# A change to a kernel

A Trainium2 kernel in Tile. Each change is traced through the code before it is run; then its result is given, and at the end why.

## The inputs

From the reference program:

~~~python
D_MODEL = 1024
BATCH = 1
SEQ = 256
DEPTH = 1
MEM_LEN = 256
HEAD_DIM = 64
LRU_WIDTH = D_MODEL // 2
LRU_BLOCKS = 8
LRU_BLOCK_W = LRU_WIDTH // LRU_BLOCKS
CONV_W = 4
LRU_C = 8.0
MOBA_HEADS = 4
MOBA_WIDTH = MOBA_HEADS * HEAD_DIM
MOBA_BLOCK = 256
MOBA_TOPK = 3
Q_CHUNK = 128
MEM_HEADS = 4
MEM_WIDTH = MEM_HEADS * HEAD_DIM
MIX_WIDTH = LRU_WIDTH + MOBA_WIDTH + MEM_WIDTH
IN_WIDTH = 2 * LRU_WIDTH + 3 * MOBA_WIDTH + MEM_WIDTH
D_FF = ((8 * D_MODEL // 3 + 127) // 128) * 128
NORM_EPS = 1e-6
DEPTH_2 = 2
CHUNK = 64
Q_BLOCK = 128
EPS = 1e-6
MAX_OFFSET = 4096
HG_HEADS = 4
HG_DK = 128
HG_DV = 128
HG_WIDTH = HG_HEADS * HG_DV
MLA_HEADS = 8
MLA_NOPE = 64
MLA_ROPE = 32
MLA_V = 64
MLA_Q_LORA = 384
MLA_KV_LORA = 256
MLA_DQK = MLA_NOPE + MLA_ROPE
MLA_WIDTH = MLA_HEADS * MLA_V
ROPE_BASE = 10000.0
N_EXPERTS = 16
N_GROUPS = 4
EXPERTS_PER_GROUP = N_EXPERTS // N_GROUPS
TOPK_GROUPS = 1
TOP_K = 2
D_EXPERT = 512
IN_COLS = int(sum(IN_SIZES))
_drawn_inputs = setup_inputs
def setup_inputs(seed=0):
    out = dict(first_inputs(seed))
    for name, value in second_inputs(seed + 1).items():
        if name != "x":
            out[name + "_2"] = value
    return out
def setup_inputs(seed=0):
    import zlib
    import numpy as np
    out = dict(_drawn_inputs(seed))
    spreads = {}
    factors = {'ffn1_norm': 3.167,
     'mix_norm': 4.784,
     'mem_norm': 8.0,
     'lru_a_b': 27.211,
     'lru_x_b': 21.348,
     'moba_q_norm': 6.528,
     'moba_k_norm': 4.124,
     'mem_q_norm': 5.165,
     'mem_k_norm': 8.0,
     'ffn2_norm': 3.191,
     'norm1_g_2': 4.068,
     'hg_lb_logits_2': 4.631,
     'hg_norm_g_2': 29.069,
     'q_norm_g_2': 21.704,
     'kv_norm_g_2': 19.268,
     'final_g_2': 8.724,
     'lru_conv_b': 3.359,
     'norm2_g_2': 8.0,
     'router_bias_2': 8.0}
    for name, (base, spread) in spreads.items():
        noise = np.random.default_rng([zlib.crc32(name.encode()), seed]).standard_normal(out[name].shape)
        drawn = base * np.exp(spread * noise) if base else spread * noise
        out[name] = __import__('jax').numpy.asarray(drawn.astype(out[name].dtype))
    for name, factor in factors.items():
        out[name] = (out[name] * factor).astype(out[name].dtype)
    return out
~~~

## The kernel

This version passes the check below. Parts that the changes do not touch are left out, as marked.

~~~python
import math
from contextlib import ExitStack, contextmanager
import numpy as np
import concourse.bacc as bacc
import concourse.bass as bass
import concourse.tile as tile
from concourse import mybir
from concourse.bass_utils import run_bass_kernel_spmd
F32 = mybir.dt.float32
F32R = mybir.dt.float32r
I32 = mybir.dt.int32
U8 = mybir.dt.uint8
AF = mybir.ActivationFunctionType
ALU = mybir.AluOpType
AX = mybir.AxisListType
ENG = mybir.EngineType
P = 128
S = 256
D = 1024
KD = 8
# ... lines 21 to 33 left out
ADA1 = tuple(range(3, 12)) + tuple(range(13, 16))
ADA2 = tuple(range(0, 20))
ADA_TM = (tuple(range(8)), tuple(range(8)))
# ... lines 37 to 48 left out
def _plan():
# ... lines 50 to 59 left out
    def ffn(pref, slots):
        wi, wo = pref + "_w_in", pref + "_w_out"
        for j in range(NFF + 2):
            if j < NFF:
                add(wi, 2048, lambda z, j=j: np.concatenate(
# ... lines 65 to 88 left out
    for l in range(2):
        def wi(key, c0, n, slots=(), l=l):
# ... lines 91 to 95 left out
        for h in range(2):
            def pk(z, h=h, l=l):
                w = z["w_in_2"][l]
                return _tok(np.concatenate([w[:, 2048:2432], w[:, 2688:2720]], axis=1), 4 * h, 4, 0, 416)
# ... lines 100 to 103 left out
        add("kvup", 2048, lambda z, l=l: np.concatenate(
# ... lines 105 to 126 left out
def _cols(v):
    v = np.asarray(v).reshape(-1)
    return v.reshape(-1, P).T
_SM = {}
def _smalls(z):
    dup = lambda v: np.concatenate([v.reshape(-1), v.reshape(-1)])
    parts = [
# ... lines 134 to 144 left out
        ("mem_q", _cols(dup(z["mem_q_norm"]))),
        ("mem_k", _cols(dup(z["mem_k_norm"]))),
        ("c", _cols(z["c_2"])),
        ("ada_b", _cols(z["ada_b_2"])),
        ("norm1_g", _cols(z["norm1_g_2"])),
        ("lb", _cols(z["hg_lb_logits_2"])),
        ("hg_norm", _cols(z["hg_norm_g_2"])),
        ("q_norm", _cols(z["q_norm_g_2"])),
        ("kv_norm", _cols(z["kv_norm_g_2"])),
        ("norm2_g", _cols(z["norm2_g_2"])),
        ("final_g", _cols(z["final_g_2"])),
        ("w_router", _tok(z["w_router_2"], 0, 8, 0, NE)),
        ("r_bias", np.broadcast_to(z["router_bias_2"].reshape(1, NE), (P, NE))),
    ]
    off = 0
    for n, a in parts:
        _SM[n] = (off, a.shape[1])
        off += a.shape[1]
    return np.ascontiguousarray(np.concatenate([a for _, a in parts], axis=1))
_CO = {}
def _consts():
    t = np.arange(P)
    iota = np.broadcast_to(np.arange(1, 257, dtype=np.float32), (P, 256))
    tri = (t[:, None] < t[None, :]).astype(np.float32)
    i4 = np.arange(4)
# ... lines 170 to 180 stand in the diff
        off += a.shape[1]
    return np.ascontiguousarray(np.concatenate([a for _, a in parts], axis=1).astype(np.float32))
# ... lines 183 to 191 stand in the diff
    t = np.arange(P)[None, :]
    out = np.zeros((P, len(LEVELS), P), np.float32)
    for i, m in enumerate(LEVELS):
        if m == 0:
            out[:, i] = s == t
        else:
            out[:, i] = (s // (2 * m) == t // (2 * m)) & (s % (2 * m) < m) & (t % (2 * m) >= m)
    return out.reshape(P, -1)
def _alibi():
    slopes = 2.0 ** (-8.0 * np.arange(1, 5) / 4)
    t = np.arange(S).reshape(2, P)
    s = np.arange(S)
    d = t.transpose(1, 0)[:, :, None, None] - s[None, None, None, :]
    b = np.where(d >= 0, -slopes[None, None, :, None] * d, NEG)
    return np.ascontiguousarray(b.astype(np.float32).reshape(P, -1))
def _lru_w(z):
    out = np.zeros((P, 2, 4, P), np.float32)
    for i, n in enumerate(("lru_a_w", "lru_x_w")):
        w = z[n][0]
        for ct in range(4):
            out[:64, i, ct, :64] = w[2 * ct]
            out[64:, i, ct, 64:] = w[2 * ct + 1]
    return out.reshape(P, -1)
def _actT(a):
    return np.ascontiguousarray(a.reshape(S, KD, P).transpose(2, 1, 0).reshape(P, -1))
def layout(z):
    w = np.zeros((len(PLAN), P, CW), np.float32)
    for i, (_, width, fn) in enumerate(PLAN):
        w[i, :, :width] = fn(z)
    return {
# ... lines 222 to 229 left out
        "pos": np.ascontiguousarray(z["positions_2"].astype(np.int32).reshape(2, P).T),
    }
class K:
    def __init__(self, tc, es, ins, out, stop=None):
        self.tc, self.nc, self.es, self.d, self.out, self.stop = tc, tc.nc, es, ins, out, stop
# ... lines 235 to 238 left out
        self.tmp = es.enter_context(tc.tile_pool(name="tmp", bufs=3))
# ... lines 240 to 245 left out
        self.sorted = {i + k for i in firsts for k in range(12 * FIXED, 12 * NPAIR)}
        self.tiles = {}
        self.base = {"pool": self.wr, "free": NBASE, "limit": len(PLAN)}
        self.xs = []
        self.owner = {}
        self.held = []
# ... lines 252 to 260 left out
    def uid(self, s):
        self.n += 1
        return f"{s}_{self.n}"
# ... lines 264 to 266 left out
    def acc(self):
        t = self.ps.tile([P, 512], F32, name=self.uid("acc"), tag="acc")
        return t
# ... lines 270 to 272 left out
    def pump(self, n=len(PLAN)):
        while self.issued < min(len(PLAN), n):
# ... lines 275 to 278 left out
            for x in self.xs:
# ... lines 280 to 303 left out
    def extra(self, pool, n, keys, cut=0):
# ... lines 305 to 309 left out
        self.xs.append({"pool": pool, "free": n, "limit": i - cut})
        self.pump()
    def extra_end(self):
        for i in self.tiles:
            assert self.owner[i] is self.base
        self.xs = []
# ... lines 316 to 322 left out
    def release(self, n=1, at=0):
        for _ in range(n):
            self.owner[self.held.pop(at)]["free"] += 1
            self.pump()
    def split(self, ap, n, wu=False):
        pool = self.wu if wu else self.ws
        hi = pool.tile([P, 512 if wu else 1024], F32R, name=self.uid("whi"), tag="whi")
        lo = pool.tile([P, 512 if wu else 1024], F32R, name=self.uid("wlo"), tag="wlo")
        m = n if wu else n // self.cuts
        for i in range(n // m):
            c = slice(i * m, (i + 1) * m)
            a = self.nc.scalar.activation(hi[:, c], ap[:, c], AF.Copy)
            d = self.nc.vector.tensor_tensor(lo[:, c], ap[:, c], hi[:, c].bitcast(F32), ALU.subtract)
        self.split_ins = a, d
        return hi, lo
# ... lines 338 to 344 left out
        self.release(at=len(self.held) - 1)
# ... lines 346 to 351 left out
    def rsqrt(self, y, m, n):
        v = self.nc.vector
        w = [P, n]
        tags = ("t1", "t1") if n == S else (f"rsi{n}", f"rst{n}")
        nb = 3 if n == S else 1
        ti = self.tmp.tile(w, I32, name=self.uid("rsi"), tag=tags[0], bufs=nb)
        t = self.tmp.tile(w, F32, name=self.uid("rst"), tag=tags[1], bufs=nb)
# ... lines 359 to 364 left out
    def squares(self, src):
        nc = self.nc
        a = self.tmp.tile([P, S], F32, name=self.uid("sqa"), tag="nm", bufs=1)
        for k in range(KD):
            sq = a if k == 0 else self.tmp.tile([P, S], F32, name=self.uid("sqk"), tag="t1", bufs=3)
# ... lines 370 to 379 left out
    def norm_tok(self, srcs, n):
# ... lines 381 to 387 left out
        dg = self.tmp.tile([P, S], F32, name=self.uid("dg"), tag="nm", bufs=1)
# ... lines 389 to 392 left out
    def sum_tok(self, ps, sq, first, last):
        for tt in range(2):
            i = self.nc.tensor.matmul(ps[:, tt:tt + 1], lhsT=sq[:, tt * P:(tt + 1) * P], rhs=self.ones[:, 0:1],
                                      start=first and tt == 0, stop=last and tt == 1)
# ... lines 397 to 402 left out
    def normed(self, src, g, sh=None, pool=None, tags=("nh", "nl"), r=None):
        nc = self.nc
        r = self.norm_chan(src) if r is None else r
        tp = pool or self.tmp
# ... lines 407 to 409 left out
        for k in range(KD):
            t = tp.tile([P, S], F32, name=self.uid("nt"), tag="t1", bufs=3)
# ... lines 412 to 434 left out
        self.release(at=len(self.held) - 1)
# ... lines 436 to 453 left out
    def ffn(self, pref, gname, slots, hooks={}):
# ... lines 455 to 463 left out
        r = self.tmp.tile([P, S], F32, name=self.uid("r"), tag="nr", bufs=1)
        accs = [self.acc() for _ in range(4)]
        pss, hs = {}, {}
        def w_in(j, ab):
            hi, lo = pss[j][1][ab]
            for k in range(KD):
                c = slice(k * P, (k + 1) * P)
                self.mm3(pss[j][0][:, ab * S:(ab + 1) * S], (hi[:, c], lo[:, c]), (nh[:, k], nl[:, k]),
                         k == 0, k == KD - 1)
        def act(j):
            ps = pss.pop(j)[0]
            sg = self.tmp.tile([P, S], F32, name=self.uid("sg"), tag="t1")
# ... lines 476 to 478 left out
            h = self.tmp.tile([P, S], F32, name=self.uid("h"), tag="t1")
# ... lines 480 to 484 left out
        for j in range(NFF + 2):
# ... lines 486 to 498 left out
            if j >= 2:
                jj = j - 2
                if jj % 2 == 0:
                    wo = self.get(pref + "_w_out")
                    hi, lo = self.split(wo[:, :1024], 1024)
                else:
                    hi, lo = self.split(wo[:, 1024:], 1024)
# ... lines 506 to 508 left out
                for o in range(KD):
                    c = slice(o * P, (o + 1) * P)
                    self.mm3(accs[o // 2][:, (o % 2) * S:(o % 2 + 1) * S], (hi[:, c], lo[:, c]), (hh, hl),
# ... lines 512 to 520 left out
        for b in range(4):
            xs = self.xT[:, 2 * b:2 * b + 2, :].rearrange("p a b -> p (a b)")
            nc.vector.scalar_tensor_tensor(xs, accs[b], 0.5, xs, ALU.mult, ALU.add)
# ... lines 524 to 526 left out
    def co(self, n):
        o, w = _CO[n]
        return self.cot[:, o:o + w]
    def hl_out(self, hi, lo, src, n):
        self.nc.scalar.activation(hi, src, AF.Copy)
        self.nc.vector.tensor_tensor(lo, src, hi.bitcast(F32), ALU.subtract)
    def headnorm(self, pss, n, dsts):
# ... lines 534 to 536 left out
        for i in range(2):
            sq = self.tmp.tile([P, 512], F32, name=self.uid("sq"), tag="sq", bufs=3)
            nc.scalar.activation(sq[:, :n], pss[i], AF.Square)
            nc.vector.tensor_reduce(m[:, i * nh:(i + 1) * nh], sq[:, :n].rearrange("p (a b) -> p a b", b=64),
                                    AX.X, ALU.add)
# ... lines 542 to 547 left out
    def attn_core(self, ps, nk, vl, yh, yl, bias=None):
# ... lines 549 to 558 left out
        v.tensor_reduce(nmax, src, AX.X, ALU.max, negate=True)
# ... lines 560 to 576 left out
    def attention(self, qpad, kT, v, yh, yl, bias):
        for p in range(2):
            for tt in range(2):
                nk = 128 if (bias is not None and tt == 0) else 256
                ps = self.acc()
# ... lines 582 to 588 left out
    def tok_proj(self, keys, nh, nl, w=512, then=None):
        pss = [self.mm() for _ in range(2)]
        n = 1024 // w
        k = 0
        for key in keys:
            for hi, lo in self.take(key, (n * w, n * w)):
                for k2 in range(n):
                    for tt in range(2):
                        t = slice(tt * P, (tt + 1) * P)
                        c = slice(k2 * w, (k2 + 1) * w)
                        self.mm3(pss[tt][:, :w], (nh[:, k, t], nl[:, k, t]), (hi[:, c], lo[:, c]), k == 0, k == KD - 1)
# ... lines 600 to 603 left out
    def heads(self, pss, n, sinks):
        nc = self.nc
        nrm = [self.at.tile([P, 512], F32, name=self.uid("qkn"), tag="qkn", bufs=2) for _ in range(2)]
        self.headnorm(pss, n, [t[:, :n] for t in nrm])
        for tt in range(2):
            t = slice(tt * P, (tt + 1) * P)
            pt = self.acc()
# ... lines 611 to 620 left out
    def mix_block(self):
# ... lines 622 to 643 left out
        for ct in range(4):
            ps = self.acc()
# ... lines 646 to 649 left out
        for ct in range(4):
            last = nc.scalar.activation(th[:, ct], av[:, ct], AF.Tanh, scale=self.sp8[:, ct:ct + 1])
        with self.tc.issue_after(last.ins):
# ... lines 653 to 681 left out
        accs = [self.mm() for _ in range(4)]
        op = lambda o: accs[o // 2][:, (o % 2) * S:(o % 2 + 1) * S]
        for k in range(4):
            if k % 2 == 0:
                pc = self.take("w_out")
            hi, lo = pc[k % 2]
            for o in range(KD):
                c = slice(o * P, (o + 1) * P)
                self.mm3(op(o), (hi[:, c], lo[:, c]), (mh[:, k], ml[:, k]), k == 0 and o % 2 == 0, False)
        for c in range(2):
            pc = self.take("w_out")
            for o4 in range(4):
                o = 4 * c + o4
                for k in range(4):
                    hi, lo = pc[k // 2]
                    w = slice((k % 2) * 512 + o4 * P, (k % 2) * 512 + (o4 + 1) * P)
                    self.mm3(op(o), (hi[:, w], lo[:, w]), (ah[:, k], al[:, k]), False, k == 3 and o % 2 == 1)
                if o % 2 == 1:
                    xs = self.xT[:, o - 1:o + 1, :].rearrange("p a b -> p (a b)")
                    v.tensor_tensor(xs, accs[o // 2], xs, ALU.add)
# ... lines 702 to 715 left out
    def lru_consts(self):
# ... lines 717 to 729 left out
        pw = self.small(4)
        v.memset(pw, 2.0 / 19)
        for n in (17, 15, 13, 11, 9, 7, 5, 3, 1):
            v.tensor_tensor(pw, pw, t, ALU.mult)
            v.tensor_scalar(pw, pw, 2.0 / n, None, ALU.add)
        v.tensor_tensor(pw, pw, s, ALU.mult)
        v.tensor_scalar(sp, lam, -1.0, 0.0, ALU.mult, ALU.max)
        v.tensor_tensor(sp, sp, pw, ALU.add)
# ... lines 738 to 742 left out
    def rope_consts(self):
# ... lines 744 to 753 left out
        for tt in range(2):
            v.tensor_scalar(a3[:, tt], self.co("inv"), pf[:, tt:tt + 1], None, ALU.mult)
        c1 = 6.28125
        c2 = float(np.float32(np.round((2 * PI - c1) * 2 ** 21) / 2 ** 21))
        c3 = float(np.float32(2 * PI - c1 - c2))
# ... lines 759 to 763 left out
        lim = float(np.nextafter(np.float32(PI), np.float32(0)))
# ... lines 765 to 797 left out
        t = self.pg.tile([P, n], dt, name=self.uid("pg"), tag="pg")
        return t
    def chan_out(self, key, nchunk, nh, nl, sink, nct=2, kt=KD):
        per = 1024 // (kt * P)
        for c in range(nchunk):
            pc = self.take(key)
            ct = 0
            for q in range(2):
                hi, lo = pc[q]
                for u in range(per):
                    if ct % 2 == 0:
                        ps = self.mm()
                    for k in range(kt):
                        o = (u * kt + k) * P
                        self.mm3(ps[:, (ct % 2) * S:(ct % 2 + 1) * S], (hi[:, o:o + P], lo[:, o:o + P]),
# ... lines 813 to 816 left out
    def hgrn_level(self, m, li, q, kk, b, s03, s13):
# ... lines 818 to 853 left out
        if m == 128:
            ps = self.acc()
# ... lines 856 to 860 left out
        for j in range(2):
            t = slice(j * P, (j + 1) * P)
            ps = self.acc()
# ... lines 864 to 873 left out
    def gates_f(self, G, sh):
# ... lines 875 to 879 left out
        uh, ul = [[self.late.tile([P, 1032], F32R, name=self.uid("lp"), tag="lp") for _ in range(2)] for _ in range(2)]
        at = lambda u, k: u[k // 4][:, (k % 4) * W:(k % 4 + 1) * W]
# ... lines 882 to 899 left out
        r = self.tmp.tile([P, S], F32, name=self.uid("r"), tag="nr", bufs=1)
        out = []
        for c in range(2):
            if c:
                with self.tc.issue_after(ih.ins), self.tc.issue_after(il.ins):
                    pc = self.take("hf")
            pss = [self.acc() for _ in range(2)]
# ... lines 907 to 917 left out
    def token_mix(self, l, then):
# ... lines 919 to 927 left out
        for ct, ps in enumerate(fps):
            t = self.tmp.tile([P, S], F32, name=self.uid("ft"), tag="t1")
# ... lines 930 to 936 left out
        cin = [self.page() for _ in range(2)]
# ... lines 938 to 945 left out
        for i, (nm, o0, nk, gn) in enumerate(segs):
            w = nk * P
            for tt in range(2):
                a = 2 * i + tt
                sq = self.tmp.tile([P, 512], F32, name=self.uid("sq"), tag="sq", bufs=3)
# ... lines 951 to 954 left out
        for i, (nm, o0, nk, gn) in enumerate(segs):
            w = nk * P
            ch, cl = [self.ga.tile([P, 1024], F32R, name=self.uid("ga"), tag="ga") for _ in range(2)]
            ch3 = ch[:, :nk * S].rearrange("p (k t) -> p k t", k=nk)
            cl3 = cl[:, :nk * S].rearrange("p (k t) -> p k t", k=nk)
            for tt in range(2):
# ... lines 961 to 963 left out
                pt = self.acc()
# ... lines 965 to 975 left out
        for h in range(4):
            c = slice(h * S, (h + 1) * S)
            v.tensor_tensor_scan(b[:, c], self.co("seg"), b[:, c], 0.0, ALU.mult, ALU.add)
        def rope(dst, src, cos, sin, nhd):
# ... lines 980 to 982 left out
            for o, c1, c2, op in ((0, cs, sn, ALU.subtract), (16, sn, cs, ALU.add)):
                t1, t2 = self.small(64), self.small(64)
                t13 = t1[:, :nhd * 16].rearrange("p (a b) -> p a b", b=16)
# ... lines 986 to 989 left out
        mq = [late() for _ in range(2)]
        mkk = [self.page() for _ in range(2)]
        mv = self.page()
        mv3 = mv[:, :].rearrange("p (t n) -> p t n", t=2)
        for h in range(2):
            pc = self.take("qup", (384, 384, 384), wu=True)
            for tt in range(2):
                t = slice(tt * P, (tt + 1) * P)
                ps = self.acc()
                for k in range(3):
                    hi, lo = pc[k]
                    self.mm3(ps[:, :384], (cT["q"][0][:, k, t], cT["q"][1][:, k, t]),
                             (hi[:, :384], lo[:, :384]), k == 0, k == 2)
# ... lines 1003 to 1007 left out
        for h in range(2):
            for tt in range(2):
                t = slice(tt * P, (tt + 1) * P)
                k3 = mkk[tt][:, :768].rearrange("p (h c) -> p h c", h=8)
                ps = self.acc()
# ... lines 1013 to 1024 left out
        def sink_q(ct, ps):
            t = self.tmp.tile([P, 512], F32, name=self.uid("sq"), tag="sq", bufs=3)
# ... lines 1027 to 1029 left out
        qT = [self.page() for _ in range(2)]
        kT = [self.page() for _ in range(2)]
        for hp in range(4):
            for dst, srcs in ((qT, mq), (kT, mkk)):
                pt = self.acc()
# ... lines 1035 to 1045 left out
        def mla_step(hp, tt):
            nk = P * (tt + 1)
            ps = self.acc()
# ... lines 1049 to 1062 left out
        pss = [self.mm() for _ in range(2)]
        k = 0
        for h in range(2):
            for hi, lo in self.take("hi"):
                for k2 in range(2):
                    for tt in range(2):
                        t = slice(tt * P, (tt + 1) * P)
                        c = slice(k2 * 512, (k2 + 1) * 512)
                        self.mm3(pss[tt], (nh[:, k, t], nl[:, k, t]), (hi[:, c], lo[:, c]), k == 0, k == KD - 1)
# ... lines 1072 to 1075 left out
        def sink_g(ct, ps):
            t = self.tmp.tile([P, 512], F32, name=self.uid("sq"), tag="sq", bufs=3)
# ... lines 1078 to 1083 left out
        pts = [self.acc() for _ in range(2)]
        ops = [self.acc() for _ in range(2)]
        m, r = self.small(8), self.small(8)
        for tt in range(2):
# ... lines 1088 to 1095 left out
            sq = self.tmp.tile([P, 512], F32, name=self.uid("sq"), tag="sq", bufs=3)
            nc.scalar.activation(sq, ps, AF.Square)
            v.tensor_reduce(m[:, 4 * tt:4 * tt + 4], sq[:, :].rearrange("p (a b) -> p a b", a=4), AX.X, ALU.add)
# ... lines 1099 to 1116 left out
        ga = [self.ga.tile([P, 1024], F32, name=self.uid("ga"), tag="ga") for _ in range(4)]
        for c in range(8):
            def sink_gates(_, ps, c=c):
# ... lines 1120 to 1143 left out
    def token_out(self, l, gh, gl_):
        self.route_pre(l)
        for c in range(4):
            pc = self.take("w_out_2")
            for u in range(2):
                hi, lo = pc[u]
                o = 2 * c + u
                ps = self.mm()
                for k in range(KD):
                    w = slice(k * P, (k + 1) * P)
                    self.mm3(ps[:, :S], (hi[:, w], lo[:, w]), (gh[:, k], gl_[:, k]), k == 0, k == KD - 1)
# ... lines 1155 to 1157 left out
    def route_w(self, l):
# ... lines 1159 to 1165 left out
        ws = self.tmp.tile([P, KD, NE], F32, name=self.uid("ww"), tag="t1")
# ... lines 1167 to 1172 left out
    def route_pre(self, l):
# ... lines 1174 to 1176 left out
        self.sqa = self.tmp.tile([P, S], F32, name=self.uid("sqa"), tag="nm", bufs=1)
    def route_sums(self, k):
        nc = self.nc
        sq = self.sqa if k == 0 else self.tmp.tile([P, S], F32, name=self.uid("sqk"), tag="t1")
# ... lines 1181 to 1184 left out
    def route(self, l):
# ... lines 1186 to 1199 left out
        pts = [[None] * 2 for _ in range(2)]
        with self.tc.issue_after(i.ins):
            logits((7,))
            lt = self.tmp.tile([P, S], F32, name=self.uid("lt"), tag="t1")
# ... lines 1204 to 1207 left out
            for g in range(2):
                for tt, t in tts:
                    pts[tt][g] = self.acc()
# ... lines 1211 to 1218 left out
        v.tensor_reduce(v3(lg, 2), lp[:, :S].rearrange("p (t g c) -> p t c g", t=2, g=4)[:, :, 0:NE], AX.X, ALU.add)
# ... lines 1220 to 1231 left out
        v.tensor_reduce(gs, p8, AX.X, ALU.max)
        def rank(src, n):
# ... lines 1234 to 1242 left out
            cnt = self.small(4 * n)
            v.tensor_reduce(cnt, gt[:, :].rearrange("p (a b) -> p a b", b=4), AX.X, ALU.add)
            return cnt
        cg = rank(gs, 2)
        ce = rank(bi, 8)
# ... lines 1248 to 1253 left out
        mm(ps[:, 0:32], lhsT=self.co("tri"), rhs=mask, start=True, stop=False)
# ... lines 1255 to 1262 left out
        cnt = self.small(8)
        v.tensor_reduce(cnt, pc[:, 0:16].rearrange("p (a b) -> p a b", a=8), AX.X, ALU.max)
        cnti = self.rt.tile([P, FIXED], I32, name=self.uid("cnti"), tag="cnti")
        v.tensor_copy(cnti, cnt[:, 0:FIXED])
# ... lines 1267 to 1269 left out
        v.tensor_reduce(den, v3(comb, 2), AX.X, ALU.add)
# ... lines 1271 to 1274 left out
        for g in range(2):
            for tt in range(2):
                c = slice(g * 512, (g + 1) * 512)
                with self.tc.issue_after(isg.ins):
                    nc.scalar.activation(h2h[:, tt, c], pts[tt][g], AF.Copy, scale=r[:, tt:tt + 1])
                with self.tc.issue_after(im.ins if g == 0 else ipq.ins):
# ... lines 1281 to 1283 left out
        self.sort(cnt, comb)
    def sort(self, cnt, comb):
        v = self.nc.vector
        n = NDYN
        w0 = self.taken
        t = lambda w, nm, dt=F32: self.rt.tile([P, w], dt, name=self.uid(nm), tag=nm)
        sq = lambda x: x[:, :].rearrange("p (i j) -> p i j", i=n)
        c = cnt[:, FIXED:NPAIR]
        a, b = c.unsqueeze(1).to_broadcast([P, n, n]), c.unsqueeze(2).to_broadcast([P, n, n])
        gt, ge, tm = t(n * n, "ogt"), t(n * n, "oge"), t(2 * n * n, "otm")
        v.tensor_tensor(sq(gt), a, b, ALU.is_gt)
        v.tensor_tensor(sq(ge), a, b, ALU.is_ge)
        v.copy_predicated(gt, self.ahd, ge)
        rk = t(n, "ork")
        v.tensor_reduce(rk, sq(gt), AX.X, ALU.add)
        io = self.co("iota")[:, 0:n]
        v.tensor_tensor(sq(ge), rk[:, :].unsqueeze(1).to_broadcast([P, n, n]),
                        self.co("rank").unsqueeze(2).to_broadcast([P, n, n]), ALU.is_equal)
        pick = sq(ge)
        out = []
        for src, nm in ((self.posm, "posp"), (comb, "comp")):
            dst = t(32, nm)
            for tt in range(2):
                o = tt * 16
                v.tensor_copy(dst[:, o:o + 2 * FIXED], src[:, o:o + 2 * FIXED])
                tm4 = tm[:, :].rearrange("p (q e j) -> p q e j", q=n, e=2)
                dims = [P, n, 2, n]
                e2 = src[:, o + 2 * FIXED:o + 16].rearrange("p (j e) -> p e j", e=2)
                v.tensor_tensor(tm4, e2.unsqueeze(1).to_broadcast(dims), pick.unsqueeze(2).to_broadcast(dims), ALU.mult)
# ... lines 1313 to 1326 stand in the diff
            for i in range(12):
                self.dyn[w0 + 12 * (FIXED + q) + i] = r + i
    def count(self, p, engs):
        src = self.cnti[0:1, p:p + 1] if p < FIXED else self.srti[0:1, p - FIXED:p - FIXED + 1]
        return self.nc.values_load(src, engines=engs, min_val=0, max_val=S)
    def onehot(self, q):
        pm = self.rt.tile([P, 2, 256], F32R, name=self.uid("pq"), tag="pq")
        for tt in range(2):
            i = self.nc.vector.tensor_tensor(
                pm[:, tt].rearrange("p (e c) -> p e c", e=4),
                self.co("iota")[:, 0:64].unsqueeze(1).to_broadcast([P, 4, 64]),
                self.posm[:, tt * 16 + 4 * q:tt * 16 + 4 * q + 4].unsqueeze(2).to_broadcast([P, 4, 64]), ALU.is_equal)
        return pm, i
    def gather(self, pm):
        nc = self.nc
        v = nc.vector
        xe = [self.page() for _ in range(2)]
        for b in range(4):
            ps = self.acc()
            for i in range(2):
                k = 2 * b + i
                for n, (tt, hh) in enumerate((tt, hh) for tt in range(2) for hh in self.h2):
                    nc.tensor.matmul(ps[:, i * S:(i + 1) * S], lhsT=hh[:, tt, k * P:(k + 1) * P], rhs=pm[:, tt],
                                     start=(n == 0), stop=(n == 3))
            for i in range(2):
# ... lines 1352 to 1359 left out
    def chain(self, last, i):
        if last is not None:
            self.tc.add_manual_dep(i.ins, last.ins.name, mybir.DependencyInfo(
                mybir.DependencyClass.NoSync, mybir.DependencyReason.DATA), reason="order")
        return i
    def weigh(self, pw, p, lo, step=0):
        dims = [P, 2, 2, 32]
        io = self.co("iota")[:, lo:lo + 32].unsqueeze(1).unsqueeze(1).to_broadcast(dims)
        if step:
            io = self.co("iota")[:, lo:lo + 64].rearrange("p (h c) -> p h c", h=2).unsqueeze(1).to_broadcast(dims)
        for tt in range(2):
            c = slice(tt * 16 + 2 * p, tt * 16 + 2 * p + 2)
            b4 = lambda t: t[:, c].unsqueeze(2).unsqueeze(3).to_broadcast(dims)
            p4 = pw[:, tt].rearrange("p (e h c) -> p e h c", e=2, h=2)
            self.nc.vector.tensor_tensor(p4, io, b4(self.posm), ALU.is_equal)
            self.nc.vector.tensor_tensor(p4, p4, b4(self.comb), ALU.mult)
    def slots(self, tag="sTo", bufs=1):
        return (self.small(1, tag="w" + tag),
                self.rt.tile([P, S], F32R, name=self.uid("sT"), tag=tag, bufs=bufs))
    def slot_w(self, pw, w, st):
        nc = self.nc
        ps = self.acc()
        for tt in range(2):
            nc.tensor.transpose(ps[:, tt * P:(tt + 1) * P], pw[:, tt], self.ident)
        j = self.tmp.tile([P, S], F32, name=self.uid("wj"), tag="t1")
        nc.scalar.activation(j, ps[:, :S], AF.Copy, accum_out=w)
        nc.vector.tensor_scalar(st, ps[:, :S], 0.0, None, ALU.is_gt)
    def scatter(self, yh, yl, st, k0=0, nk=KD, c0=0):
        nc = self.nc
        for b in range(nk // 2):
            ps = self.acc()
            for i in range(2):
                c = slice(c0 + (2 * b + i) * P, c0 + (2 * b + i + 1) * P)
                nc.tensor.matmul(ps[:, i * S:(i + 1) * S], lhsT=yh[:, c], rhs=st, start=True, stop=False)
                last = nc.tensor.matmul(ps[:, i * S:(i + 1) * S], lhsT=yl[:, c], rhs=st, start=False, stop=True)
# ... lines 1395 to 1398 left out
        return last
# ... lines 1400 to 1402 left out
    def y_page(self, y, pss, w):
        for n in range(2):
            c = slice(n * 512, (n + 1) * 512)
            self.y_out(y[0][:, c], y[1][:, c], pss[n], w)
    def sq512(self, dt=F32):
        return self.tmp.tile([P, 512], dt, name=self.uid("sq"), tag="sq", bufs=3)
# ... lines 1409 to 1414 left out
    def pick(self, pm, h):
        ps = self.acc()
# ... lines 1417 to 1419 left out
    def over_pick(self, p, lo):
        nc = self.nc
        pm = self.tmp.tile([P, 2, P], F32R, name=self.uid("pm"), tag="t1")
        dims = [P, 2, 2, 32]
        io = self.co("iota")[:, lo:lo + 32].unsqueeze(1).unsqueeze(1).to_broadcast(dims)
        for tt in range(2):
            pb = self.posm[:, tt * 16 + 2 * p:tt * 16 + 2 * p + 2].unsqueeze(1).unsqueeze(3).to_broadcast(dims)
            nc.vector.tensor_tensor(pm[:, tt].rearrange("p (h e c) -> p h e c", h=2, e=2), io, pb, ALU.is_equal)
        xs = self.sq512()
        for h in range(2):
            ps = self.pick(pm, h)
            r = slice(64 * h, 64 * h + 64)
            nc.scalar.activation(xs[r], ps[r], AF.Copy)
        return xs
    def over_turn(self, xs, ox):
        pt = self.acc()
        for j in range(4):
            last = self.nc.tensor.transpose(pt[:, j * P:(j + 1) * P], xs[:, j * P:(j + 1) * P], self.ident)
        p4 = pt[:, :].rearrange("p (j h s) -> p h j s", j=4, h=2)
        for h in range(2):
            self.modulated(ox[:, h], p4[:, h], h, 64)
        return last
    def gate_up(self, ps, gu, x, ks=range(KD), last=None):
        for k in ks:
            for g in range(4):
                e, w = divmod(g, 2)
                last = self.chain(last, self.nc.tensor.matmul(
                    ps[32 * g:32 * g + 32, :], lhsT=x(k, e), rhs=gu[k // 4][w][e][:, (k % 4) * 512:(k % 4 + 1) * 512],
                    start=(k == 0), stop=(k == KD - 1)))
        return last
    def swiglu(self, tg, out):
        pt = self.acc()
        for f in range(4):
            self.nc.tensor.transpose(pt[:, f * P:(f + 1) * P], tg[:, f * P:(f + 1) * P], self.ident)
        p4 = pt[:, :].rearrange("p (f w s) -> p f w s", f=8, w=2)
        sg = self.tmp.tile([P, S], F32, name=self.uid("sg"), tag="t1")
        sg3 = sg[:, :].rearrange("p (f s) -> p f s", f=8)
        self.nc.scalar.activation(sg3, p4[:, :, 0], AF.Silu)
        self.nc.vector.tensor_tensor(out.rearrange("p (f s) -> p f s", f=8), sg3, p4[:, :, 1], ALU.mult)
    def down(self, pss, dn, hT):
        last = None
        for n in range(2):
            for f2 in range(2):
                for g in range(4):
                    e, fh = divmod(g, 2)
                    o = (2 * fh + f2) * 64 + 32 * e
                    last = self.chain(last, self.nc.tensor.matmul(
                        pss[n][32 * g:32 * g + 32, :], lhsT=hT[:, o:o + 32],
                        rhs=dn[fh][e][:, f2 * D + n * 512:f2 * D + (n + 1) * 512], start=(f2 == 0), stop=(f2 == 1)))
        return last
    def down2(self, pss, dn, h0, h1):
        last = None
        for n in range(2):
            for f in range(4):
                for g in range(4):
                    e, s = divmod(g, 2)
                    o = f * 64 + 32 * e
                    last = self.chain(last, self.nc.tensor.matmul(
                        pss[n][32 * g:32 * g + 32, :], lhsT=(h1 if s else h0)[:, o:o + 32],
                        rhs=dn[f // 2][e][:, (f % 2) * D + n * 512:(f % 2) * D + (n + 1) * 512],
                        start=(f == 0), stop=(f == 3)))
        return last
# ... lines 1482 to 1495 stand in the diff
                    self.gate_up(ps, gu, lambda k, e: ox[:, k // 4, (k % 4) * 64 + 32 * e:(k % 4) * 64 + 32 * e + 32])
                    t2 = self.sq512()
                    nc.scalar.activation(t2, ps, AF.Copy)
                    self.swiglu(t2, h2)
    def downs(self, p, cv, dn, hT, y, w, more):
        nc, tc = self.nc, self.tc
        pss = [self.mm() for _ in range(2)]
# ... lines 1503 to 1521 stand in the diff
        c = [tt * 16 + 2 * p + e for tt in range(2)]
        pos = self.small(2)
        for tt in range(2):
            src = self.posm[:, c[tt]:c[tt] + 1]
            v.scalar_tensor_tensor(pos[:, tt:tt + 1], src, float(lo), src, ALU.is_gt, ALU.mult)
        o = min(lo, P)
        io = self.co("iota")[:, o:o + P]
        pm = self.tmp.tile([P, 2, P], F32R, name=self.uid("pm"), tag="t1")
        for tt in range(2):
            v.tensor_scalar(pm[:, tt], io, pos[:, tt:tt + 1], None, ALU.is_equal)
        xo = []
        for h in range(2):
            ps = self.pick(pm, h)
            xs = self.sq512()
            nc.scalar.activation(xs, ps, AF.Copy)
            pt = self.acc()
            for i in range(4):
                nc.tensor.transpose(pt[:, i * P:(i + 1) * P], xs[:, i * P:(i + 1) * P], self.ident)
            x = self.sq512()
            self.modulated(x[:, :], pt[:, :].rearrange("p (k s) -> p k s", k=4), h, P)
            xo.append(x)
        def load(i, half):
            t = self.page()
            nc.sync.dma_start(out=t, in_=self.weight(w0 + 12 * p + i)[:, half * 1024:(half + 1) * 1024])
            return t
        gps = [self.acc() for _ in range(2)]
# ... lines 1548 to 1553 left out
                        nc.tensor.matmul(gps[u], lhsT=xo[h][:, k * P:(k + 1) * P], rhs=t[:, k2 * 512:(k2 + 1) * 512],
                                         start=(h == 0 and k == 0), stop=(h == 1 and k == 3))
        sg = self.sq512()
        nc.scalar.activation(sg, gps[0], AF.Silu)
        v.tensor_tensor(sg, sg, gps[1], ALU.mult)
        pt = self.acc()
        for f in range(4):
            nc.tensor.transpose(pt[:, f * P:(f + 1) * P], sg[:, f * P:(f + 1) * P], self.ident)
        hT = self.sq512()
        nc.scalar.activation(hT, pt, AF.Copy)
        pw = self.tmp.tile([P, 2, P], F32, name=self.uid("pw"), tag="t1")
        for tt in range(2):
            v.tensor_scalar(pw[:, tt], io, pos[:, tt:tt + 1], self.comb[:, c[tt]:c[tt] + 1], ALU.is_equal, ALU.mult)
        w, st = self.slots()
        self.slot_w(pw, w, st)
        pss = [self.acc() for _ in range(2)]
        for f in range(4):
            t = load(8 + 2 * (f // 2) + e, f % 2)
            for n in range(2):
                nc.tensor.matmul(pss[n], lhsT=hT[:, f * P:(f + 1) * P], rhs=t[:, n * 512:(n + 1) * 512],
                                 start=(f == 0), stop=(f == 3))
        for n in range(2):
            yh, yl = self.sq512(F32R), self.sq512(F32R)
            self.y_out(yh, yl, pss[n], w)
            self.scatter(yh, yl, st, 4 * n, 4)
# ... lines 1579 to 1589 stand in the diff
    def moe(self, l, ahead):
        nc = self.nc
        v = nc.vector
        self.l = l
        self.route(l)
        engs = [ENG.PE, ENG.Activation, ENG.DVE]
        w0 = self.taken
        self.pump()
        tg = [self.rt.tile([P, 512], F32, name=self.uid("tg"), tag=f"tg{i}") for i in range(2)]
        nc.gpsimd.memset(tg[1], 0.0)
        xe = self.gather(self.pm0)
        prev = cvp = None
        more = [self.rt.tile([P, D], F32R, name=self.uid("y2"), tag=f"y2{i}") for i in range(2)]
        more += self.slots("st2")
        def more_scatter():
            with self.tc.If(cvp > 64):
                self.scatter(more[0], more[1], more[3])
        for p in range(NPAIR):
            base = (p % 2) * P
            pw = self.rt.tile([P, 2, P], F32, name=self.uid("pw"), tag="pw")
            self.weigh(pw, p, 0)
            gu = [[[self.get(nm) for _ in range(2)] for nm in ("w_gate_2", "w_up_2")] for _ in range(2)]
            x = lambda lvl: lambda k, e: xe[k // 4][:, (k % 4) * S + base + 64 * e + 32 * lvl:
                                                    (k % 4) * S + base + 64 * e + 32 * lvl + 32]
            hT = [self.rt.tile([P, S], F32, name=self.uid("hT"), tag=f"hT{i}") for i in range(3)]
            ps = self.mm()
            last = self.gate_up(ps, gu, x(0))
            nc.scalar.activation(tg[0], ps, AF.Copy)
            cv = self.count(p, engs)
            with self.tc.issue_after(last.ins):
# ... lines 1620 to 1636 stand in the diff
                xe = self.gather(self.onehot(p // 2 + 1)[0])
            dn = [[self.get("w_down_2") for _ in range(2)] for _ in range(2)]
            if p == NPAIR - 1:
                ahead()
            y = [self.pga.tile([P, D], F32R, name=self.uid("pg"), tag="pg") for _ in range(2)]
            with ExitStack() as after:
                if last is not None:
                    after.enter_context(self.tc.issue_after(last.ins))
                self.downs(p, cv, dn, hT, y, w, more)
# ... lines 1646 to 1652 stand in the diff
    def final_diag(self):
        self.dgg = self.nh_p.tile([P, KD, P], F32, name=self.uid("nh"), tag="nh")
        for k in range(KD):
            self.nc.gpsimd.tensor_scalar(self.dgg[:, k], self.ident, self.s("final_g")[:, k:k + 1], None, ALU.mult)
    def final(self):
        nc = self.nc
        mm = nc.tensor.matmul
        ot = self.nh_p.tile([P, 2, D], F32, name=self.uid("nl"), tag="nl")
        rss = self.mm()
        po = [[self.mm() for _ in range(2)], None]
        def diag(ks):
            for tt in range(2):
                for k in ks:
                    mm(po[k // 4][tt][:, (k % 4) * P:(k % 4 + 1) * P], lhsT=self.xT[:, k, tt * P:(tt + 1) * P],
                       rhs=self.dgg[:, k], start=True, stop=True)
        pre = []
        for k0, n in ((0, 2), (2, 2), (4, 2), (6, 1), (7, 1)):
            sq = self.sq512()
            nc.scalar.activation(sq[:, :n * S], self.xT[:, k0:k0 + n, :].rearrange("p a b -> p (a b)"), AF.Square)
            if k0 < 4:
                a = self.tmp.tile([P, S], F32, name=self.uid("sqa"), tag="t1", bufs=3)
                nc.gpsimd.tensor_tensor(a, sq[:, :S], sq[:, S:], ALU.add)
                diag((k0, k0 + 1))
                pre.append(a)
            else:
                while pre:
                    self.sum_tok(rss, pre.pop(0), len(pre) == 1, False)
                for i in range(n):
                    last = self.sum_tok(rss, sq[:, i * S:(i + 1) * S], False, k0 + i == KD - 1)
        po[1] = [self.mm(), self.acc()]
        with self.tc.issue_after(last.ins):
# ... lines 1684 to 1698 left out
    def run(self):
# ... lines 1700 to 1709 left out
        self.ahd = cp.tile([P, NDYN ** 2], U8, name="ahd")
# ... lines 1711 to 1716 left out
        self.ident = self.co("ident")
# ... lines 1718 to 1724 left out
        with ExitStack() as b1:
            self.ws = b1.enter_context(tc.tile_pool(name="ws", bufs=3))
            self.adp = b1.enter_context(tc.tile_pool(name="adp", bufs=2))
            with tc.tile_pool(name="wk", bufs=1) as wk:
# ... lines 1729 to 1734 left out
                with tc.tile_pool(name="wk0", bufs=1) as wk0:
# ... lines 1736 to 1750 left out
                    def masks():
                        nc.gpsimd.tensor_copy(self.mk, self.mf)
                        nc.gpsimd.tensor_copy(self.bef, self.co("before"))
                        nc.gpsimd.tensor_copy(self.ahd, self.co("ahead"))
                        self.rope_consts()
                    with tc.tile_pool(name="fp", bufs=3) as self.fp, \
                            tc.tile_pool(name="xr1", bufs=NX_FFN1) as xr:
# ... lines 1758 to 1763 left out
                    self.at = at.enter_context(tc.tile_pool(name="at", bufs=1, side="right"))
                    self.cuts = 2
                    self.mem_kv()
                with tc.tile_pool(name="wk2", bufs=1) as wk2, at:
# ... lines 1768 to 1773 left out
            with tc.tile_pool(name="xr2", bufs=NX_FFN2) as xr:
                self.extra(xr, NX_FFN2, ("ffn2_w_in", "ffn2_w_out", "ada"))
                with tc.tile_pool(name="fp", bufs=3) as self.fp:
# ... lines 1777 to 1787 left out
        for l in range(2):
            with ExitStack() as b2:
# ... lines 1790 to 1803 left out
                self.rt = b2.enter_context(tc.tile_pool(name="rtp", bufs=1))
                self.pg = b2.enter_context(tc.tile_pool(name="pgm", bufs=NPAGE_MOE))
# ... lines 1806 to 1810 left out
                last = ExitStack()
                b2.push(last)
                self.extra(last.enter_context(tc.tile_pool(name="xr32", bufs=NX_MOE[2])), NX_MOE[2], mk_, TAIL)
                def ahead():
                    if l == 0:
                        last.close()
# ... lines 1817 to 1820 left out
                self.moe(l, ahead)
# ... lines 1822 to 1825 left out
def body(tc, ins, out, stop=None):
    with ExitStack() as es:
        K(tc, es, ins, out, stop).run()
def kernel(**inputs):
    z = {k: np.asarray(v) for k, v in inputs.items()}
    arrs = layout(z)
    nc = bacc.Bacc("TRN2", target_bir_lowering=False, num_devices=1, dynamic_dma_scratch_size=1024)
    ins = {n: nc.dram_tensor(f"in_{n}_dram", a.shape, mybir.dt.from_np(a.dtype), kind="ExternalInput").ap()
           for n, a in arrs.items()}
    out = nc.dram_tensor("out_0_dram", (P, KD * S), F32, kind="ExternalOutput").ap()
    with tile.TileContext(nc) as tc:
        body(tc, ins, out)
    r = run_bass_kernel_spmd(nc, [{f"in_{n}_dram": a for n, a in arrs.items()}], core_ids=[0])
    o = np.asarray(r.results[0]["out_0_dram"]).reshape(P, 2, D)
    return np.ascontiguousarray(o.transpose(1, 0, 2).reshape(1, S, D))
~~~

## The check

Each version is built for the chip and then run in the instruction-level simulator with its race detector on. The run must end, and the outputs must be finite and agree with the reference within bounds. A version can fail by a data race, a semaphore race, a deadlock, NaN or inf, wrong values, a read of memory that it has not written, or a refusal by the build. The simulator fills memory that was never written with NaN and refuses most reads of bytes that still belong to an earlier tile. Tile gives a tile its slot at its first write; tiles of one tag take their slots in the order in which the code first writes them, while other ready work may be reordered; a deadlock over slots is found when the kernel is built.

## Change 1, to the kernel above

~~~diff
--- before.py
+++ after.py
@@ -170,11 +170,12 @@
     before = np.broadcast_to((i4[None, :] < i4[:, None]).astype(np.float32).reshape(1, 16), (P, 16))
     ip = np.arange(NPAIR - 2)
     ahead = np.broadcast_to((ip[None, :] < ip[:, None]).astype(np.float32).reshape(1, -1), (P, ip.size ** 2))
+    spare = np.broadcast_to(np.array([NORMAL - x for x in LIMITS[FIXED:]], np.float32), (P, NDYN))
     rank = np.broadcast_to(np.array(RANKS, np.float32), (P, NDYN))
     inv = np.broadcast_to((10000.0 ** (-np.arange(16) / 16)).astype(np.float32), (P, 16))
     seg = np.broadcast_to((np.arange(256) % 64 != 0).astype(np.float32), (P, 256))
     parts = [("ident", np.eye(P, dtype=np.float32)), ("iota", iota), ("tri", tri), ("before", before),
-             ("ahead", ahead), ("rank", rank), ("inv", inv), ("seg", seg)]
+             ("ahead", ahead), ("rank", rank), ("spare", spare), ("inv", inv), ("seg", seg)]
     off = 0
     for n, a in parts:
         _CO[n] = (off, a.shape[1])
@@ -183,9 +184,10 @@
 FIXED = 2
 NDYN = NPAIR - FIXED
 RANKS = (0, 3, 1, 4, 2, 5)
+LIMITS = tuple([96] * FIXED + [96 if r < 3 else 64 for r in RANKS])
 NORMAL = 96
-LAST = 224
-RARE_AT = 3
+HALF = 64
+RARE_AT = 1
 LEVELS = (64, 32, 16, 8, 4, 2, 1, 0)
 def _masks():
     s = np.arange(P)[:, None]
@@ -1313,14 +1315,17 @@
                 v.tensor_reduce(dst[:, o + 2 * FIXED:o + 16], tm[:, :].rearrange("p (a b) -> p a b", b=n), AX.X, ALU.add)
             out.append(dst)
         self.posm, self.comb = out
-        srt = t(2 * n + 1, "srt")
+        srt = t(3 * n + 2, "srt")
         for k, src in enumerate((c, io)):
             v.tensor_tensor(sq(gt), src.unsqueeze(1).to_broadcast([P, n, n]), pick, ALU.mult)
             v.tensor_reduce(srt[:, k * n:(k + 1) * n], sq(gt), AX.X, ALU.add)
         v.tensor_scalar(srt[:, n:2 * n], srt[:, n:2 * n], 12.0, float(w0 + 12 * (FIXED - 1)), ALU.mult, ALU.add)
-        v.tensor_reduce(srt[:, 2 * n:], cnt, AX.X, ALU.max)
+        top = srt[:, 2 * n + 1:3 * n + 2]
+        v.tensor_tensor(top[:, 1:], srt[:, 0:n], self.co("spare"), ALU.add)
+        v.tensor_reduce(top[:, 0:1], cnt[:, 0:FIXED], AX.X, ALU.max)
+        v.tensor_reduce(srt[:, 2 * n:2 * n + 1], top, AX.X, ALU.max)
         self.srti = t(2 * n + 1, "srti", I32)
-        v.tensor_copy(self.srti, srt)
+        v.tensor_copy(self.srti, srt[:, 0:2 * n + 1])
         for q in range(n):
             r = self.nc.values_load(self.srti[0:1, n + q:n + q + 1], engines=[ENG.SP], min_val=w0,
                                     max_val=w0 + 12 * NPAIR - 12)
@@ -1482,14 +1487,19 @@
     def more_gate_up(self, p, cv, gu, x1, tg, h2, pw):
         nc, tc = self.nc, self.tc
         ox = self.rt.tile([P, 2, S], F32, name=self.uid("ox"), tag="ox")
+        more = LIMITS[p] > HALF
         with tc.If(cv > 32):
-            xs = self.over_pick(p, 64)
+            if more:
+                xs = self.over_pick(p, 64)
             ps = self.mm()
             last = self.gate_up(ps, gu, x1, range(4))
-            last = self.chain(last, self.over_turn(xs, ox))
+            if more:
+                last = self.chain(last, self.over_turn(xs, ox))
             self.weigh(pw, p, 0, 1)
             last = self.gate_up(ps, gu, x1, range(4, 8), last)
             nc.scalar.activation(tg, ps, AF.Copy)
+            if not more:
+                return
             with tc.issue_after(last.ins):
                 with tc.If(cv > 64):
                     ps = self.mm()
@@ -1503,19 +1513,22 @@
         with tc.If(cv > 32) as c:
             last = self.down2(pss, dn, hT[0], hT[1])
             self.y_page(y, pss, w)
-            with tc.issue_after(last.ins):
-                with tc.If(cv > 64):
-                    w2, st2 = more[2:]
-                    pw = self.tmp.tile([P, 2, P], F32, name=self.uid("pw"), tag="t1")
-                    ps2 = [self.acc() for _ in range(2)]
-                    last = self.down(ps2, dn, hT[2])
-                    with tc.issue_after(last.ins):
-                        self.weigh(pw, p, 64)
-                        self.slot_w(pw, w2, st2)
-                    self.y_page(more[:2], ps2, w2)
+            if LIMITS[p] > HALF:
+                with tc.issue_after(last.ins):
+                    with tc.If(cv > 64):
+                        self.more_down(p, dn, hT, more)
         with c.Else():
             self.down(pss, dn, hT[0])
             self.y_page(y, pss, w)
+    def more_down(self, p, dn, hT, more):
+        w2, st2 = more[2:]
+        pw = self.tmp.tile([P, 2, P], F32, name=self.uid("pw"), tag="t1")
+        ps2 = [self.acc() for _ in range(2)]
+        last = self.down(ps2, dn, hT[2])
+        with self.tc.issue_after(last.ins):
+            self.weigh(pw, p, 64)
+            self.slot_w(pw, w2, st2)
+        self.y_page(more[:2], ps2, w2)
     def rare(self, p, e, lo, w0):
         nc = self.nc
         v = nc.vector
@@ -1579,11 +1592,12 @@
     def rest(self, w0):
         engs = [ENG.PE, ENG.Activation, ENG.DVE, ENG.SP]
         load = lambda i: self.count(i, engs)
-        top = self.nc.values_load(self.srti[0:1, 2 * NDYN:2 * NDYN + 1], engines=engs, min_val=0, max_val=S)
+        top = self.nc.values_load(self.srti[0:1, 2 * NDYN:2 * NDYN + 1], engines=engs, min_val=0,
+                                  max_val=S + NORMAL - HALF)
         with self.tc.If(top > NORMAL):
             for p in range(NPAIR):
                 cv = load(p)
-                for lo in (NORMAL, LAST):
+                for lo in (LIMITS[p], LIMITS[p] + P):
                     with self.tc.If(cv > lo):
                         for e in range(2):
                             self.rare(p, e, lo, w0)
@@ -1620,17 +1634,17 @@
                 self.more_gate_up(p, cv, gu, x(1), tg[1], hT[2], pw)
             gu = None
             self.release(8)
-            if p > 0:
+            if p > 0 and LIMITS[p - 1] > HALF:
                 more_scatter()
             w, st = self.slots("sT", 2)
             self.slot_w(pw, w, st)
             last = None
             if prev is not None:
                 self.scatter(*prev, 0, 4)
+            for i in range(2):
+                self.swiglu(tg[i], hT[i])
             if p == RARE_AT:
                 self.rest(w0)
-            for i in range(2):
-                self.swiglu(tg[i], hT[i])
             if prev is not None:
                 last = self.scatter(*prev, 4, 4, 512)
             if p % 2 == 1 and p < NPAIR - 1:
@@ -1646,7 +1660,8 @@
             prev, cvp = (y[0], y[1], st), cv
             dn = None
             self.release(4)
-        more_scatter()
+        if LIMITS[-1] > HALF:
+            more_scatter()
         if l == 1:
             self.final_diag()
         self.scatter(*prev)
~~~

### Trace

1. The hunks, in order.
   - Constants: a new "spare" block of NDYN columns in `parts`, between "rank" and "inv".
   - Globals: `LIMITS` and `HALF` are new, `LAST` goes, and `RARE_AT` drops from 3 to 1.
   - `sort`: `srt` grows from 2n+1 to 3n+2 columns, with a view `top`; `srti` keeps 2n+1.
   - `more_gate_up`: `over_pick`, `over_turn` and the third level are built only if `LIMITS[p] > HALF`.
   - `downs`: the third level moves into `more_down`, under the same condition.
   - `rest`: new `max_val`, and the `lo` pair comes from `LIMITS`.
   - `moe`: `more_scatter` is conditional, and `rest` comes after the two `swiglu` calls, at p = 1.

2. Values. NPAIR is 16/2 = 8, consistent with FIXED = 2 and six RANKS. RANKS (0,3,1,4,2,5) give LIMITS = (96,96,96,64,96,64,96,64). `spare` has six entries: 0,32,0,32,0,32. `_consts` reads `NORMAL`, `LIMITS` and `FIXED`, which are defined below it, but only when it is called, and `layout` runs after the module is loaded. The comprehension in `LIMITS` uses only `RANKS`, defined the line above.

3. Do the offsets of "inv" and "seg" shift wrongly? `_CO[n] = (off, a.shape[1])` is computed over the same `parts` that are concatenated, and `co` reads by name, so they move together. The allocation of `cot` is left out. The growth is 24 bytes per partition, and `srt` grows by 28 bytes before padding; the space total cannot be formed.

4. `sort` by hand, n = 6. `srt` has 20 columns. Columns 0:6 hold the counts in the order of `RANKS` and 6:12 the weight indices, both written by the `for k` loop, the indices then scaled in place by the `tensor_scalar` after it. `top = srt[:, 13:20]` is seven wide. `top[:,1:]` is columns 14:20, six wide, matching `srt[:, 0:n]` and `co("spare")`. `top[:,0:1]` is column 13, from `cnt[:, 0:FIXED]`. The reduce then writes column 12 from 13:20, all of them written. The copy takes columns 0:13 into the 13-wide `srti`. Every operand of these is in SBUF on VectorE, F32 but for the I32 `srti`, and the shapes fit. The Trainium skill says the pipeline drain does not make same-engine read-after-write safe, but Tile derives those waits from its tile tracking, and all these are ordinary tile accesses.

5. Does `top > NORMAL` mean "some pair exceeds its limit"? For limit 64 the value is cv + 32, above 96 exactly when cv > 64. For limit 96 it is cv. Fixed pairs use cnt directly, limit 96. The equivalence is exact. The largest value is 256 + 32 = 288, and `max_val=S + NORMAL - HALF` is 288, so the bound holds.

6. Does position q really hold the count whose limit it is given? `pick` compares `rk` with `co("rank")`, so row q selects the pair of rank RANKS[q]; the posm, comb, count and index rows all use that `pick`. Even with a bad guess of which pairs are large, step 5's test covers the remainder by count.

7. Coverage by `rare`. iota is 1..256. For lo = 64, o = 64 covers 65..192; for lo = 192, o = min(192,128) = 128 covers 129..256, with `pos` zeroed unless above 192, leaving 193..256. For lo = 96: 97..224, then 225..256. No slot is missed or counted twice: the first two levels weigh `iota[0:64]`, which is 1..64, and level three 65..96 only for limit 96.

8. `more_gate_up`, p = 3 (limit 64). `xs` is not set and not used, because both uses sit under `if more`. `last` passes from the first `gate_up` to the second. `return` inside `with tc.If` leaves the block through its normal exit; everything after it belongs to the third level. p = 0 and p = 2 take the old path. `ox` and `hT[2]` are then declared without a write at p = 3, 5, 7. Does that hold a slot? A slot is given at first write, so none is taken. `hT[2]` is read only in `more_down`, which the same limit guards, so no unwritten read arises.

9. The `more` tiles. Written for p = 0,1,2,4,6 under cv > 64; read at the next trip when `LIMITS[p - 1] > HALF`: trips 1,2,3,5,7, under `cvp > 64`. Each conditional write has its matching conditional read before the next write. After the loop `LIMITS[-1]` is 64 and p = 7 wrote nothing, so skipping is right. At p = 4, with p = 3 having cv > 64, no stale scatter happens because the call is absent. `more_down` receives `dn`, `hT`, `more`, and takes `self.tc`; `more[2:]` is the weight and `st2`, as before.

10. `rest` moved to p = 1. Who writes what it reads? `posm`, `comb`, `cnti`, `srti`, `dyn` and `h2` are all set in `route`, before the loop. `rare` loads weights straight from DRAM into its own pages, for any pair, without the weight ring. `xe` is live with two pages at p = 1 just as at p = 3, both odd trips before the next gather; `h2` is still read in later trips in either case. `prev` exists at p = 1. Live registers: `cv` and the six SP indices; an earlier point leaves no more of them live, since `rare` needs all six anyhow.

11. Does the new order with `swiglu` cause a slot cycle or overwriting? `swiglu` takes one acc and one "t1" tile, both done at its own end, and writes `hT0` and `hT1`, whose former readers are p = 0's `downs`, earlier in the code. `rare` uses its own `hT` from "sq", its own `sTo` slots, and none of tg or hT. The tiles held across the If include `w`, `st` (tag sT, two bufs), the `prev` pages and `hT`; none is of tags t1, sq or acc. Within `rare`, `pm`, then `pw` and `j`, need at most three t1 slots. The xT additions by `rare` and by the two halves of `scatter` are tracked accesses, and a sum takes any order within the bounds.

12. PSUM. `rare` runs inside its own If as a discrete unit, so its acc tiles do not interleave with `swiglu`'s. Banks are per tile, and the accumulate starts are unchanged. Is `LAST` used in omitted lines? The printed code shows only the replaced use.

13. Weighing. No hunk leaves a wrong value, an unwritten read or an unmatched condition. The riskiest new access is the never-written `hT[2]` and `ox` at limit-64 pairs, closed by `if LIMITS[p] > HALF:` around the only reader and by `if not more: return`. Next is the scratch `top` overlaying `srt`, closed by the column ranges 12, 13 and 14:20 being disjoint. The version is forecast to pass.

Verdict before the run: it passes the check (chance of passing: 85 in 100).

### Result

The version passed the check. It also gave the right result on a Trainium2 chip.

## Why change 1 passed

A near version deadlocked:

~~~text
DeadlockException: Deadlock detected!
Tile pq_2716_15424 (needed by I-15425, InstTensorTensor from kernel.py::1340) is waiting for a slot of tag 'pq' of pool 'rtp' (bufs=1); all of that tag's slots are held by pq_2636_14718.
Tile pw_2652_14870 (needed by I-14871, InstTensorTensor from kernel.py::1379) is waiting for a slot of tag 'pw' of pool 'rtp' (bufs=1); all of that tag's slots are held by pw_2604_14458.
Tile pg_1263_9647 (needed by I-9594, BassTileConditionalBlock from kernel.py::1597) is waiting for a slot of tag 'pg' of pool 'pgm' (bufs=2); all of that tag's slots are held by pg_1217_9328, pg_1218_9329.
[cut]
~~~

From that version to this one:

~~~diff
--- before.py
+++ after.py
@@ -188,5 +188,5 @@
 NORMAL = 96
 HALF = 64
-RARE_AT = 0
+RARE_AT = 1
 LEVELS = (64, 32, 16, 8, 4, 2, 1, 0)
 def _masks():
~~~

The riskiest edit is `RARE_AT`, which sets the trip at which `rest` runs. Every `load` in `rare` takes a `self.page()` tile, tag 'pg', and the message gives that tag in pool 'pgm' two slots. `gather` takes two pages for `xe`, so while `xe` has a reader to come there is no slot for `rare`.

`xe` serves two trips: `base = (p % 2) * P`. At p = 0 the second half is still to be read by trip 1. With `RARE_AT = 0`, the block `with self.tc.If(top > NORMAL):` in `rest` needs pages while both are held, and the reads that would free them come later in the code. The message shows this: a BassTileConditionalBlock waits for 'pg', with both slots held by pg_1217 and pg_1218, likely the `xe` pair. The waits on 'pw' and 'pq' are likely later trips queued behind it.

With `RARE_AT = 1` the last readers of that `xe`, `self.gate_up(ps, gu, x(0))` and `more_gate_up` with `x(1)`, stand earlier in trip 1. The next `gather` comes after `if p == RARE_AT:`, so both pages can be released to `rare`. The old value 3 is odd as well, which protected the kernel before. The slot rule comes from the message and the stated behaviour of Tile; the order comes from the code.

The trace in hindsight. Step 10 faced the deciding place but closed it with a false fact: "`xe` is live with two pages at p = 1 just as at p = 3". At `rest` in those trips `xe` has no reader left; were it live, both 'pg' slots would be taken and `rare` would block, as at p = 0. Its remark "odd trips before the next gather" is the right condition, without its reason. Step 11 listed t1, sq and acc but did not count 'pg'.

The two-slot figure appears only in the message; `NPAGE_MOE` and the setting of `self.pga` are left out. Step 10's claims on h2 and registers rest partly on left-out lines. The result settles that the new order and `LIMITS` pass the check.

To carry over. When a rarely taken block moves to another loop trip, count the slots of each tag it needs against tiles that still have readers later in the code. Here a buffer filled every second trip leaves its pages free only in odd trips, after its last read and before the next gather.
